# Attention block reworked: additive masks and softmax in PSUM, TensorE transposes of the probabilities, and a new split of the PSUM banks

A Trainium2 kernel in Tile, reviewed for correctness before it was run.

## The reference

~~~python
import jax, jax.numpy as jnp
from jax import lax
import numpy as np
D_MODEL = 1024
BATCH = 1
SEQ = 256
DEPTH = 2
N_MIXERS = 2
HEAD_DIM = 64
N_HEADS = D_MODEL // HEAD_DIM
MIX_WIDTH = N_HEADS * HEAD_DIM
N_KV_A = max(1, N_HEADS // 8)
N_KV_B = max(1, N_HEADS // 4)
WINDOW = 128
MOBA_BLOCK = 256
MOBA_TOPK = 3
MOBA_Q_CHUNK = 16
ROPE_THETA = 10000.0
NORM_EPS = 1e-5
NEG = -1e30
N_LAYERS_A = (DEPTH + 1) // 2
N_LAYERS_B = DEPTH // 2
IN_A = 2 * MIX_WIDTH + 2 * N_KV_A * HEAD_DIM
IN_B = 2 * MIX_WIDTH + 2 * N_KV_B * HEAD_DIM
kernel_name = "hybrid_swa_sink_moba_gated"
def rmsnorm(x, g):
    xf = x.astype(jnp.float32)
    y = xf * lax.rsqrt(jnp.mean(xf * xf, axis=-1, keepdims=True) + NORM_EPS)
    return (y * g.astype(jnp.float32)).astype(x.dtype)
def rope_tables(seq):
    pos = jnp.arange(seq, dtype=jnp.float32)
    inv = ROPE_THETA ** (-jnp.arange(0, HEAD_DIM, 2, dtype=jnp.float32) / HEAD_DIM)
    ang = pos[:, None] * inv[None, :]
    return jnp.cos(ang), jnp.sin(ang)
def apply_rope(x, cos, sin):
    half = HEAD_DIM // 2
    x1, x2 = x[..., :half], x[..., half:]
    c, s = cos[None, :, None, :], sin[None, :, None, :]
    out = jnp.concatenate([x1 * c - x2 * s, x2 * c + x1 * s], axis=-1)
    return out.astype(x.dtype)
def split_proj(h, w_in, n_kv):
    B, S, _ = h.shape
    proj = h @ w_in
    kvw = n_kv * HEAD_DIM
    q = proj[..., :MIX_WIDTH].reshape(B, S, N_HEADS, HEAD_DIM)
    k = proj[..., MIX_WIDTH:MIX_WIDTH + kvw].reshape(B, S, n_kv, HEAD_DIM)
    v = proj[..., MIX_WIDTH + kvw:MIX_WIDTH + 2 * kvw].reshape(B, S, n_kv, HEAD_DIM)
    z = proj[..., MIX_WIDTH + 2 * kvw:]
    return q, k, v, z
def sliding_window_sink_attention(q, k, v, sinks):
    B, S, H, d = q.shape
    kvh = k.shape[2]
    G = H // kvh
    nq = S // WINDOW
    scale = 1.0 / np.sqrt(d)
    qb = q.reshape(B, nq, WINDOW, kvh, G, d)
    pad = ((0, 0), (WINDOW, 0), (0, 0), (0, 0))
    kb = jnp.pad(k, pad).reshape(B, nq + 1, WINDOW, kvh, d)
    vb = jnp.pad(v, pad).reshape(B, nq + 1, WINDOW, kvh, d)
    kband = jnp.concatenate([kb[:, :-1], kb[:, 1:]], axis=2)
    vband = jnp.concatenate([vb[:, :-1], vb[:, 1:]], axis=2)
    s = jnp.einsum('bnikgd,bnjkd->bnkgij', qb, kband).astype(jnp.float32) * scale
    i = jnp.arange(WINDOW)[:, None]
    j = jnp.arange(2 * WINDOW)[None, :]
    band = (j > i) & (j <= i + WINDOW)
    not_pad = (jnp.arange(nq)[:, None, None] > 0) | (j[None] >= WINDOW)
    mask = band[None] & not_pad
    s = jnp.where(mask[None, :, None, None], s, NEG)
    sink = jnp.broadcast_to(sinks.astype(jnp.float32).reshape(kvh, G)[None, None, :, :, None, None],
                            s.shape[:-1] + (1,))
    p = jax.nn.softmax(jnp.concatenate([s, sink], axis=-1), axis=-1)[..., :-1]
    o = jnp.einsum('bnkgij,bnjkd->bnikgd', p.astype(v.dtype), vband)
    return o.reshape(B, S, H, d)
def moba_attention(q, k, v):
    B, S, H, d = q.shape
    kvh = k.shape[2]
    G = H // kvh
    nb = -(-S // MOBA_BLOCK)
    Sp = nb * MOBA_BLOCK
    scale = 1.0 / np.sqrt(d)
    pad = ((0, 0), (0, Sp - S), (0, 0), (0, 0))
    kblk = jnp.pad(k, pad).reshape(B, nb, MOBA_BLOCK, kvh, d).transpose(0, 3, 1, 2, 4)
    vblk = jnp.pad(v, pad).reshape(B, nb, MOBA_BLOCK, kvh, d).transpose(0, 3, 1, 2, 4)
    kmean = jnp.mean(kblk.astype(jnp.float32), axis=3)
    qg = q.reshape(B, S, kvh, G, d)
    gate = jnp.einsum('bskgd,bknd->bskgn', qg.astype(jnp.float32), kmean)
    qblock = jnp.arange(S) // MOBA_BLOCK
    past = jnp.arange(nb)[None, :] < qblock[:, None]
    gate = jnp.where(past[None, :, None, None, :], gate, NEG)
    kk = min(MOBA_TOPK, nb)
    _, idx = lax.top_k(gate, kk)
    nc = S // MOBA_Q_CHUNK
    q_c = qg.reshape(B, nc, MOBA_Q_CHUNK, kvh, G, d).transpose(1, 0, 2, 3, 4, 5)
    idx_c = idx.reshape(B, nc, MOBA_Q_CHUNK, kvh, G, kk).transpose(1, 0, 2, 3, 4, 5)
    bi = jnp.arange(B)[:, None, None, None, None]
    ki = jnp.arange(kvh)[None, None, :, None, None]
    def chunk(args):
        ci, qc, ic = args
        t0 = ci * MOBA_Q_CHUNK
        t = t0 + jnp.arange(MOBA_Q_CHUNK)
        cblk = t0 // MOBA_BLOCK
        ksel = kblk[bi, ki, ic]
        vsel = vblk[bi, ki, ic]
        s_sel = jnp.einsum('bqkgd,bqkgsnd->bqkgsn', qc, ksel).astype(jnp.float32) * scale
        slot_ok = jnp.arange(kk) < cblk
        s_sel = jnp.where(slot_ok[:, None], s_sel, NEG)
        kown = lax.dynamic_index_in_dim(kblk, cblk, axis=2, keepdims=False)
        vown = lax.dynamic_index_in_dim(vblk, cblk, axis=2, keepdims=False)
        s_own = jnp.einsum('bqkgd,bknd->bqkgn', qc, kown).astype(jnp.float32) * scale
        kpos = cblk * MOBA_BLOCK + jnp.arange(MOBA_BLOCK)
        causal = kpos[None, :] <= t[:, None]
        s_own = jnp.where(causal[None, :, None, None, :], s_own, NEG)
        nsel = kk * MOBA_BLOCK
        logits = jnp.concatenate([s_sel.reshape(B, MOBA_Q_CHUNK, kvh, G, nsel), s_own], axis=-1)
        p = jax.nn.softmax(logits, axis=-1).astype(v.dtype)
        o = jnp.einsum('bqkgm,bqkgmd->bqkgd', p[..., :nsel],
                       vsel.reshape(B, MOBA_Q_CHUNK, kvh, G, nsel, d))
        o = o + jnp.einsum('bqkgn,bknd->bqkgd', p[..., nsel:], vown)
        return o
    out = lax.map(chunk, (jnp.arange(nc), q_c, idx_c))
    return out.transpose(1, 0, 2, 3, 4, 5).reshape(B, S, H, d)
def setup_inputs(seed: int = 0) -> dict:
    key = jax.random.key(seed)
    ks = jax.random.split(key, 7)
    x = jax.random.normal(ks[0], (BATCH, SEQ, D_MODEL), jnp.float32)
    norm_g = 1.0 + 0.02 * jax.random.normal(ks[1], (DEPTH, D_MODEL), jnp.float32)
    w_in_a = jax.random.normal(ks[2], (N_LAYERS_A, D_MODEL, IN_A), jnp.float32) * D_MODEL ** -0.5
    sinks_a = jax.random.normal(ks[3], (N_LAYERS_A, N_HEADS), jnp.float32)
    w_in_b = jax.random.normal(ks[4], (N_LAYERS_B, D_MODEL, IN_B), jnp.float32) * D_MODEL ** -0.5
    w_out = jax.random.normal(ks[5], (DEPTH, MIX_WIDTH, D_MODEL), jnp.float32) * MIX_WIDTH ** -0.5
    final_g = 1.0 + 0.02 * jax.random.normal(ks[6], (D_MODEL,), jnp.float32)
    return {"x": x, "norm_g": norm_g, "w_in_a": w_in_a, "sinks_a": sinks_a,
            "w_in_b": w_in_b, "w_out": w_out, "final_g": final_g}
def reference(x, norm_g, w_in_a, sinks_a, w_in_b, w_out, final_g):
    B, S, _ = x.shape
    cos, sin = rope_tables(S)
    h = x
    for i in range(DEPTH):
        hn = rmsnorm(h, norm_g[i])
        j = i // N_MIXERS
        if i % N_MIXERS == 0:
            q, k, v, z = split_proj(hn, w_in_a[j], N_KV_A)
            q, k = apply_rope(q, cos, sin), apply_rope(k, cos, sin)
            o = sliding_window_sink_attention(q, k, v, sinks_a[j])
        else:
            q, k, v, z = split_proj(hn, w_in_b[j], N_KV_B)
            q, k = apply_rope(q, cos, sin), apply_rope(k, cos, sin)
            o = moba_attention(q, k, v)
        o = o.reshape(B, S, MIX_WIDTH) * jax.nn.silu(z)
        h = h + o @ w_out[i]
    return rmsnorm(h, final_g)
_drawn_inputs = setup_inputs
def setup_inputs(seed=0):
    import zlib
    import numpy as np
    out = dict(_drawn_inputs(seed))
    spreads = {}
    factors = {'norm_g': 8.0, 'sinks_a': 3.151, 'final_g': 2.729}
    for name, (base, spread) in spreads.items():
        noise = np.random.default_rng([zlib.crc32(name.encode()), seed]).standard_normal(out[name].shape)
        drawn = base * np.exp(spread * noise) if base else spread * noise
        out[name] = __import__('jax').numpy.asarray(drawn.astype(out[name].dtype))
    for name, factor in factors.items():
        out[name] = (out[name] * factor).astype(out[name].dtype)
    return out
~~~

## The kernel before

This version passed the check below.

~~~python
from contextlib import ExitStack, contextmanager
import numpy as np
import concourse.bass as bass
import concourse.tile as tile
from concourse import mybir
from concourse._compat import with_exitstack
F32 = mybir.dt.float32
F16 = mybir.dt.float16
BF16 = mybir.dt.bfloat16
U32 = mybir.dt.uint32
F32R = mybir.dt.float32r
AF = mybir.ActivationFunctionType
OP = mybir.AluOpType
S, D, H, HD, P = 256, 1024, 16, 64, 128
KT = D // P
T = S // P
TCX = {'schedule_with_timeline_sim': True}
SYNC = mybir.DependencyInfo(mybir.DependencyClass.Sync, mybir.DependencyReason.DATA)
PACE = 2
WPOOL = (6, 7, 8, 9, 10, 12, 13, 16, 17, 19, 20, 22, 23, 24, 25, 28, 30, 31, 34, 36, 38, 39, 41, 42, 43, 44, 46, 47, 48, 51, 53, 54, 55)
PNP = ((0, 0, 1, 0), (0, 0, 1, 1), (0, 1, 0, 1), (0, 1, 1, 0), (0, 1, 1, 1), (1, 0, 0, 0), (1, 0, 1, 0), (1, 1, 1, 0))
PSV = ((0, 0, 1, 0), (0, 0, 1, 1), (0, 1, 0, 1), (0, 1, 1, 0), (1, 1, 1, 0))
PSCALE = 4096.0
RPL = [(0, 1, 0), (0, 1, 1), (1, 'k'), (1, 1, 0), (1, 1, 1)]
BDP = ((1, 1),)
GLP = [(0, 0), (1, 0), (1, 1)]
SZP = [(0, 0), (0, 3), (1, 1)]
NRAW, NHI, NLO = 4, 8, 8
PRI0 = {'tr': -185.1, 'skv': -345.0, 'st': -372.0, 'kv': -93.4, 'sq0': -378.2, 'q0': -54.6, 'sz0': -416.4, 'z0': -41.1, 'a0': -142.2, 'sq1': -73.6, 'q1': -125.3, 'a1': -156.4, 'sz1': -158.0, 'z1': -31.1, 'so0': -360.9, 'o0': 17.2, 'so1': -103.2, 'o1': -39.6, 'r0': -138.0, 'r1': 21.5, 'rk': -107.9, 'p0': -118.5, 'p1': 29.8, 'e0': -99.9, 'e1': -247.7, 'f0': -197.9, 'f1': -254.0}
PRI1 = {'r0': -102.1, 'r1': -128.1, 'tr': 25.5, 'skv': -2.9, 'st': -281.7, 'kv': -97.4, 'sq0': -95.7, 'q0': -83.6, 'sz0': -20.3, 'z0': -7.5, 'a0': -176.2, 'sq1': -58.7, 'q1': -73.4, 'a1': -177.4, 'sz1': -74.6, 'z1': 87.9, 'so0': 80.5, 'o0': -32.3, 'so1': -88.6, 'o1': 91.0, 'rk': -31.6, 'p0': -215.2, 'p1': -14.3, 'e0': -145.1, 'e1': -189.1, 'f0': -90.9, 'f1': -119.3}
NSM, NAB, NPT = 5, 4, 4
NMM, NTR = 4, 1
NW = 9
ORDER = [(0, 0), (1, 0), (1, 1), (0, 1)]
ORDER1 = [(0, 0), (0, 1), (1, 0), (1, 1)]
STEP = 0.1
EPS = 1e-05
NEG = -1e+30
@with_exitstack
def trunk(ctx: ExitStack, tc: tile.TileContext, xT, gf, sinks, consts, wkva, w, out):
    nc = tc.nc
    const = ctx.enter_context(tc.tile_pool(name="const", bufs=1))
    wp = ctx.enter_context(tc.tile_pool(name="wp", bufs=4))
    act = ctx.enter_context(tc.tile_pool(name="act", bufs=1))
    work = ctx.enter_context(tc.tile_pool(name="work", bufs=2))
    psum = ctx.enter_context(tc.tile_pool(name="psum", bufs=2, space=bass.MemoryType.PSUM))
    @contextmanager
    def at(p):
        old = tc.cur_priority
        tc.cur_priority = int(p * 1000)
        yield
        tc.cur_priority = old
    hg = const.tile([P, 2 * KT + KT * S], F32)
    g = hg[:, :2 * KT].rearrange("p (l k) -> p l k", l=2)
    h = hg[:, 2 * KT:].rearrange("p (k s) -> p k s", s=S)
    cst = const.tile([P, 640], F32)
    msk = const.tile([P, 3, P], F32)
    nsink = const.tile([P, H], F32)
    one = const.tile([P, 2], F32)
    warm = const.tile([P, 2], F32)
    wz = const.tile([P, 128], BF16)
    nc.vector.memset(wz, 0.0)
    nc.vector.memset(one, 1.0)
    nc.scalar.activation(warm, one, AF.Exp)
    pw = psum.tile([P, 512], F32, name="mm", bufs=NMM)
    for i in range(NW):
        nc.tensor.matmul(pw, wz, wz[:, :1].to_broadcast([P, 512]), start=True, stop=True)
    nc.vector.tensor_copy(warm, pw[:, :2])
    ident = cst[:, 0:128]
    cs = cst[:, 128:640].rearrange("p (c s) -> p c s", c=2)
    zero, low, below = (msk[:, i] for i in range(3))
    chunks = []
    lastload = [None]
    def load(src, shape, first=None):
        n = src.shape[-1]
        t = []
        for i in range(src.shape[1]):
            r = wp.tile([P, n], F32, name="wraw", bufs=NRAW)
            if first is None:
                lastload[0] = nc.sync.dma_start(r, src[:, i])
            else:
                for a, b in ((2 * i, 2 * i + 1), (2 * i + 1, 2 * i + 2)) if i <= 1 else ((2 * i, 2 * i + 2),):
                    x0 = 2 * KT + a * S if a else 0
                    nc.sync.dma_start(first[:, x0:2 * KT + b * S], xT[:, x0:2 * KT + b * S])
                    for c0, c1 in ((0, 256), (256, 512)) if a == 0 else (((a - 2 * i) * 512, (b - 2 * i) * 512),):
                        nc.sync.dma_start(r[:, c0:c1], src[:, i, c0:c1])
            t.append(r)
        chunks.append((t, shape))
    los = []
    def split(j):
        pieces = []
        for r in chunks[j][0]:
            n = r.shape[-1]
            a = wp.tile([P, n], F32R, name="whi", bufs=NHI)
            b = wp.tile([P, n], F32R, name="wlo", bufs=NLO)
            eng = nc.gpsimd if len(los) in WPOOL else nc.vector
            for c0, c1 in (((0, 256), (256, 512), (512, n)), ((0, 512), (512, n)))[len(los)] if len(los) < 2 else ((0, n),):
                ia = nc.scalar.activation(a[:, c0:c1], r[:, c0:c1], AF.Copy)
                ib = eng.tensor_sub(b[:, c0:c1], r[:, c0:c1], a[:, c0:c1].bitcast(F32))
            if PACE and len(los) >= PACE:
                tc.add_manual_dep(ia.ins, los[-PACE].ins.name, SYNC, reason="pace")
            los.append(ib)
            w = chunks[j][1]
            pieces.append([x.rearrange("p (k n) -> p k n", n=w) for x in (a, b)])
        return pieces
    load(w[0], 512, hg)
    load(wkva, 256)
    nc.sync.dma_start(cst, consts[:, :640])
    nc.sync.dma_start(msk[:, 1:], consts[:, 640:].rearrange("p (k s) -> p k s", s=P))
    nc.sync.dma_start(nsink, sinks)
    for j in range(1, w.shape[0]):
        load(w[j], 256 if j in (1, 2, 3, 7, 8, 9, 10) else 512)
    gfin = wp.tile([P, D], F32, name="wraw", bufs=NRAW)
    nc.sync.dma_start(gfin, gf)
    nc.gpsimd.memset(msk[:, 0], 0.0)
    mhalf = const.tile([P, T], F32)
    nc.vector.memset(mhalf, -0.5)
    sink = const.tile([P, H], F32)
    nc.vector.tensor_copy(sink, nsink)
    nc.vector.tensor_scalar(nsink, sink, -1.0, None, op0=OP.mult)
    acc = {}
    last = [None]
    def quads():
        return act.tile([P, 2, 2, S], F32R, name="quad", bufs=6)
    def split_h(layer, k, hs):
        if k % 2 == 0:
            q = quads()
            hs += [q[:, 0], q[:, 1]]
        hi, lo = hs[k][:, 0], hs[k][:, 1]
        gc = g[:, layer, k:k + 1]
        nc.scalar.activation(hi, h[:, k], AF.Copy, scale=gc)
        nc.vector.scalar_tensor_tensor(lo, h[:, k], gc, hi.bitcast(F32), op0=OP.mult, op1=OP.subtract)
    def square(layer, k):
        q = work.tile([P, S], F32, name="sq", bufs=4)
        if layer == 0 and k % 2 == 0:
            nc.gpsimd.tensor_mul(q, h[:, k], h[:, k])
        else:
            nc.scalar.activation(q, h[:, k], AF.Square)
        if k:
            nc.gpsimd.tensor_add(acc[layer][-1], acc[layer][-1], q)
        else:
            acc.setdefault(layer, []).append(q)
    def stats(layer):
        a = acc[layer]
        ps = psum.tile([P, T, 2], F32, name="tr", bufs=NTR)
        for t in range(T):
            for i in range(len(a)):
                nc.tensor.matmul(ps[:, t], a[i][:, t * P:(t + 1) * P], one, start=i == 0, stop=i == len(a) - 1)
        ms = work.tile([P, T], F32, name="ms")
        nc.vector.tensor_scalar(ms, ps[:, :, 0], 1.0 / D, EPS, op0=OP.mult, op1=OP.add)
        r = work.tile([P, T], F32, name="rstd")
        nc.gpsimd.tensor_tensor(r, ms, mhalf, op=OP.pow)
        pr = psum.tile([P, S], F32, name="tr", bufs=NTR)
        for t in range(T):
            nc.tensor.matmul(pr[:, t * P:(t + 1) * P], r[:, t:t + 1].to_broadcast([P, P]), ident,
                             start=True, stop=True)
        return r, pr
    hs = []
    for k in range(KT):
        split_h(0, k, hs)
    for k in range(KT):
        square(0, k)
    for layer in range(2):
        nkv = 2 if layer == 0 else 4
        per = H // nkv
        if layer == 0:
            jq, jz, jo = [0, 2], [3, 4], [5, 6]
            jkv = 1
        else:
            jkv, jq, jz, jo = 7, [8, 9], [10, 11], [12, 13]
        B = 100 * layer
        PRI = (PRI0, PRI1)[layer]
        def cols(hw, j, k, width):
            if width == 512:
                return [x[:, k % 2, j * P:(j + 1) * P] for x in hw[k // 2]]
            return [x[:, k % 4, j % 2 * P:j % 2 * P + P] for x in hw[j // 2 * 2 + k // 4]]
        def block(ps, hw, j, k, width):
            wh, wl = cols(hw, j, k, width)
            nc.tensor.matmul(ps, wh, hs[k][:, 0], start=k == 0, stop=False)
            nc.tensor.matmul(ps, wh, hs[k][:, 1], start=False, stop=False)
            nc.tensor.matmul(ps, wl, hs[k][:, 0], start=False, stop=k == KT - 1)
        def rope(aps, pool=False):
            n = sum(x.shape[1] for x in aps)
            t1 = work.tile([P, n, S], F32, name="t1")
            t2 = work.tile([P, n, S], F32, name="t2")
            n = 0
            for x in aps:
                m = x.shape[1]
                nc.vector.stream_shuffle(t2[:, n:n + m], x, [(i + 16) % 32 for i in range(32)])
                nc.vector.tensor_mul(t1[:, n:n + m], x, csr[:, 0, None].to_broadcast([P, m, S]))
                n += m
            eng = nc.gpsimd if pool else nc.vector
            eng.tensor_mul(t2, t2, csr[:, 1, None].to_broadcast([P, n, S]))
            eng.tensor_add(t1, t1, t2)
            return t1
        def q_proj(c):
            front = layer == 0 and c == 0
            with at(B + PRI["sq%d" % c]):
                hw = split(jq[c])
            with at(B + PRI["q%d" % c]):
                if front:
                    pq = [psum.tile([P, S], F32, name="mm", bufs=NMM) if i < 2 else psum.tile([P, S], F32, name="sc")
                          for i in range(4)]
                    for k in range(KT):
                        for j in range(4):
                            block(pq[j], hw, j, k, 512)
                    return [[x[:, None] for x in pq[:2]], [x[:, None] for x in pq[2:]]]
                r = []
                for u in range(2):
                    ps = psum.tile([P, 2, S], F32, name="mm", bufs=NMM)
                    for j in range(2):
                        for k in range(KT):
                            block(ps[:, j], hw, 2 * u + j, k, 256)
                    r.append([ps])
                return r
        pq = q_proj(0) if layer == 0 else None
        with at(B + PRI["skv"]):
            if layer == 0:
                hw = split(jkv)
            else:
                with tc.issue_after(last[0].ins):
                    hw = split(jkv)
        tc.cur_priority = int(1000 * (B + PRI["kv"]))
        pk = psum.tile([P, 2, S], F32, name="mm", bufs=NMM)
        for j in range(2):
            for k in range(KT):
                block(pk[:, j], hw, j, k, 256 if layer == 0 else 512)
        if layer == 1:
            pv = psum.tile([P, T, nkv * HD], F32, name="mm", bufs=NMM)
            for t in range(T):
                for k in range(KT):
                    xh, xl = hs[k][:, 0, t * P:(t + 1) * P], hs[k][:, 1, t * P:(t + 1) * P]
                    hi, lo = (x[:, k % 2, 2 * P:] for x in hw[k // 2])
                    nc.tensor.matmul(pv[:, t], xh, hi, start=k == 0, stop=False)
                    nc.tensor.matmul(pv[:, t], xh, lo, start=False, stop=False)
                    nc.tensor.matmul(pv[:, t], xl, hi, start=False, stop=k == KT - 1)
        with at(B + PRI["st"]):
            rstd, pr = stats(layer)
            csr = work.tile([P, 2, S], F32, name="csr", bufs=1)
            nc.vector.tensor_mul(csr, cs, pr[:, None].to_broadcast([P, 2, S]))
            rh = work.tile([P, S], F32, name="rh", bufs=1)
            nc.vector.tensor_scalar(rh, pr, 0.5, None, op0=OP.mult)
        def q_part(c, pq):
            qs = act.tile([P, 8, S], F32R, name="qs", bufs=2)
            for u in range(2):
                q = rope(pq[u], (layer, c, u) in RPL)
                with at(B + PRI["p%d" % c]):
                    for i in range(2):
                        a, b = slice(64 * i, 64 * i + 64), slice(64 - 64 * i, 128 - 64 * i)
                        hi, lo = qs[a, 4 * u + i:4 * u + 4:2], qs[b, 4 * u + i:4 * u + 4:2]
                        nc.scalar.activation(hi, q[a], AF.Copy)
                        nc.vector.tensor_sub(lo, q[a], hi.bitcast(F32))
            return qs
        if layer == 0:
            with at(B + PRI["r0"]):
                qs0 = q_part(0, pq)
        vs = act.tile([P, T, nkv, HD], F32, name="vs")
        ks = act.tile([P, nkv, 2, S], F32R, name="ks")
        tc.cur_priority = int(1000 * (B + PRI["rk"]))
        kr = rope([pk[:, :nkv // 2]], (layer, "k") in RPL)
        for i in range(2):
            a, b = slice(64 * i, 64 * i + 64), slice(64 - 64 * i, 128 - 64 * i)
            nc.scalar.activation(ks[a, i::2, i], kr[a], AF.Copy)
            nc.scalar.activation(ks[b, i::2, 1 - i], kr[a], AF.Copy)
            nc.vector.tensor_sub(ks[b, i::2, i], kr[a], ks[a, i::2, i].bitcast(F32))
            nc.vector.tensor_sub(ks[a, i::2, 1 - i], kr[a], ks[a, i::2, i].bitcast(F32))
        if layer == 0:
            vt = work.tile([P, S], F32, name="vt", bufs=1)
            nc.scalar.activation(vt, pk[:, 1], AF.Copy)
            pv = psum.tile([P, T, P], F32, name="tr", bufs=NTR)
            for t in range(T):
                nc.tensor.transpose(pv[:, t], vt[:, t * P:(t + 1) * P], ident)
        for t in range(T):
            nc.scalar.activation(vs[:, t], pv[:, t].rearrange("p (n d) -> p n d", d=HD), AF.Copy,
                                 scale=rstd[:, t:t + 1])
        gt = {}
        sz = act.tile([P, KT, S], F32, name="sz")
        def attn(c, b, u, qs):
            band = layer == 0 and b == 1
            wide = layer == 1 and b == 1
            nh, nk = (2, S) if wide else (4, P)
            groups = range(4 // nh)
            h0 = 8 * c + 4 * u
            mx = work.tile([P, 4], F32, name="mx", bufs=4)
            nm = work.tile([P, 4], F32, name="nm", bufs=4)
            rs = work.tile([P, 4], F32, name="rs", bufs=4)
            sms = [work.tile([P, nh, nk], F32, name="sm", bufs=NSM) for _ in groups]
            for n0 in range(0, 4, 2):
                sc = psum.tile([P, 2, S], F32, name="sc")
                for n in range(n0, n0 + 2):
                    qh, kv = qs[:, 4 * u + n, b * P:(b + 1) * P], (h0 + n) // per
                    if b == 0:
                        nc.tensor.matmul(sc[:, n - n0].rearrange("p (f s) -> p f s", f=2), qh, ks[:, kv, :, :P],
                                         start=True, stop=True)
                        continue
                    for f in range(2):
                        nc.tensor.matmul(sc[:, n - n0], qh, ks[:, kv, f], start=f == 0, stop=f == 1)
                two = [P, 2, P]
                if band:
                    nc.vector.copy_predicated(sc[:, :, P:], low.bitcast(U32)[:, None].to_broadcast(two), sc[:, :, :P])
                if b == 0:
                    nc.vector.tensor_add(sms[0][:, n0:n0 + 2], sc[:, :, P:], low[:, None].to_broadcast(two))
                for n in range(n0, n0 + 2):
                    o = sms[n // nh][:, n % nh]
                    a, m = sc[:, n - n0, :nk], o
                    if band:
                        a, m = sc[:, n - n0, P:], zero
                    elif b == 1:
                        m = msk[:, :2].rearrange("p k s -> p (k s)")
                    nc.vector.tensor_tensor_reduce(out=o, in0=a, in1=m, scale=1.0, scalar=-3e38, op0=OP.add,
                                                   op1=OP.max, accum_out=mx[:, n:n + 1])
            if layer == 0:
                es = work.tile([P, 4], F32, name="es", bufs=4)
                nc.vector.scalar_tensor_tensor(nm, mx, -0.125, nsink[:, h0:h0 + 4], op0=OP.mult, op1=OP.min)
                nc.vector.tensor_add(es, nm, sink[:, h0:h0 + 4])
                nc.scalar.activation(es, es, AF.Exp)
            else:
                nc.vector.tensor_scalar(nm, mx, -0.125, None, op0=OP.mult)
            for n in range(4):
                o = sms[n // nh][:, n % nh]
                nc.scalar.activation(o, o, AF.Exp, bias=nm[:, n:n + 1], scale=0.125, accum_out=rs[:, n:n + 1])
            if layer == 0:
                nc.vector.tensor_add(rs, rs, es)
            ri = work.tile([P, 4], F32, name="ri", bufs=4)
            nc.vector.reciprocal(ri, rs)
            nc.vector.tensor_scalar(ri, ri, PSCALE, None, op0=OP.mult)
            pool = (layer, c, b, u) in PNP
            po = psum.tile([P, 2, P], F32, name="o", bufs=1)
            for g in groups:
                sm = sms[g]
                ab = work.tile([P, 2, nh, nk], F16, name="ab", bufs=NAB)
                if pool:
                    nc.gpsimd.tensor_mul(sm, sm, ri[:, nh * g:nh * g + nh, None].to_broadcast([P, nh, nk]))
                    nc.scalar.activation(ab[:, 0], sm, AF.Copy)
                    nc.vector.tensor_sub(ab[:, 1], sm, ab[:, 0])
                else:
                    for n in range(nh):
                        r = ri[:, nh * g + n:nh * g + n + 1]
                        nc.scalar.activation(ab[:, 0, n], sm[:, n], AF.Copy, scale=r)
                        nc.vector.scalar_tensor_tensor(ab[:, 1, n], sm[:, n], r, ab[:, 0, n], op0=OP.mult, op1=OP.subtract)
                abT = work.tile([P, 2, nh, nk // P, P], F16, name="abT", bufs=NAB)
                nc.sync.dma_start(abT.rearrange("p a n k s -> p (a n k) s"), ab.rearrange("p a n k -> p (a n k)"),
                                  transpose=True)
                p = work.tile([P, nh, nk // P, P], F32, name="pT", bufs=NPT)
                (nc.vector if (layer, c, b, u) in PSV else nc.gpsimd).tensor_add(p, abT[:, 0], abT[:, 1])
                pT = [p[:, :, kt] for kt in range(nk // P)]
                if band:
                    p1 = work.tile([P, 4, P], F32, name="pT", bufs=NPT)
                    eng = nc.gpsimd if (c, u) in BDP else nc.vector
                    eng.tensor_mul(p1, pT[0], below[:, None].to_broadcast([P, 4, P]))
                    eng.tensor_sub(pT[0], pT[0], p1)
                    pT = [p1, pT[0]]
                for kt in range(b + 1):
                    for par in range(2):
                        nc.tensor.matmul(po[64 * par:64 * par + 64, g:g + nh // 2], vs[:, kt, h0 // per],
                                         pT[kt][:, par::2], start=kt == 0, stop=kt == b)
            if (c, u) not in gt:
                gt[c, u] = quads()
            sl = slice(b * P, (b + 1) * P)
            gf = work.tile([P, 2, P], F32, name="gf")
            nc.vector.scalar_tensor_tensor(gf, po, 1.0 / PSCALE, sz[:, 4 * c + 2 * u:4 * c + 2 * u + 2, sl],
                                           op0=OP.mult, op1=OP.mult)
            gh, gl = gt[c, u][:, :, 0, sl], gt[c, u][:, :, 1, sl]
            last[0] = nc.scalar.activation(gh, gf, AF.Copy)
            (nc.gpsimd if (c, u) in GLP else nc.vector).tensor_sub(gl, gf, gh.bitcast(F32))
        def zproj(c):
            with at(B + PRI["sz%d" % c]):
                hw = split(jz[c])
            with at(B + PRI["z%d" % c]):
                for f in range(4):
                    ps = psum.tile([P, S], F32, name="mm", bufs=NMM)
                    for k in range(KT):
                        c0 = f % 2 * P
                        wh, wl = (x[:, k % 4, c0:c0 + P] for x in hw[f // 2 * 2 + k // 4])
                        nc.tensor.matmul(ps, wh, hs[k][:, 0], start=k == 0, stop=False)
                        nc.tensor.matmul(ps, wh, hs[k][:, 1], start=False, stop=False)
                        nc.tensor.matmul(ps, wl, hs[k][:, 0], start=False, stop=k == KT - 1)
                    with at(B + PRI["e%d" % c]):
                        z = work.tile([P, S], F32, name="z")
                        th = work.tile([P, S], F32, name="th")
                        nc.vector.tensor_mul(z, ps, rh)
                        nc.scalar.activation(th, z, AF.Tanh)
                        if (c, f) in SZP:
                            nc.gpsimd.tensor_mul(th, th, z)
                            nc.gpsimd.tensor_add(sz[:, 4 * c + f], th, z)
                        else:
                            nc.vector.scalar_tensor_tensor(sz[:, 4 * c + f], th, 1.0, z, op0=OP.add, op1=OP.mult)
        def outp_t(c, final):
            with at(B + PRI["so%d" % c]):
                hw = split(jo[c])
            with at(B + PRI["o%d" % c]):
                for dt in range(KT):
                    ps = psum.tile([P, S], F32, name="mm", bufs=NMM)
                    c0 = (dt % 4) * P
                    for k in range(4):
                        wh, wl = (x[:, k % 2, c0:c0 + P] for x in hw[dt // 4 * 2 + k // 2])
                        gh, gl = gt[c, k // 2][:, k % 2, 0], gt[c, k // 2][:, k % 2, 1]
                        nc.tensor.matmul(ps, wh, gh, start=k == 0, stop=False)
                        nc.tensor.matmul(ps, wh, gl, start=False, stop=False)
                        nc.tensor.matmul(ps, wl, gh, start=False, stop=k == 3)
                    with at(B + PRI["f%d" % c]):
                        nc.vector.tensor_add(h[:, dt], h[:, dt], ps)
                        if final:
                            split_h(1, dt, nhs)
                            square(1, dt)
        def to_rows():
            with at(B + PRI["tr"]):
                for t in range(T):
                    for i in range(2):
                        pt = psum.tile([P, 4, P], F32, name="tr", bufs=NTR)
                        sl = h[:, 4 * i:4 * i + 4, t * P:(t + 1) * P]
                        for k in range(4):
                            nc.tensor.transpose(pt[:, k], sl[:, k], ident)
                        nc.scalar.activation(sl, pt, AF.Copy)
        def outp_r(c, final):
            with at(B + PRI["so%d" % c]):
                hw = split(jo[c])
            with at(B + PRI["o%d" % c]):
                for t in range(T):
                    tok = slice(t * P, (t + 1) * P)
                    cols = [(0, 512), (512, 512)]
                    if final and t == 1:
                        cols = [(0, 512), (512, 256), (768, 256)]
                    st = work.tile([P, 4], F32, name="st")
                    if final:
                        hf = act.tile([P, 2, 2, P], F32, name="hf", tag="quad", bufs=6)
                        gk = gfin.rearrange("p (k s) -> p k s", s=P)
                    for j, (c0, n) in enumerate(cols):
                        ps = psum.tile([P, n], F32, name="mm", bufs=NMM)
                        for k in range(4):
                            wh, wl = (x[:, k % 2, c0 % 512:c0 % 512 + n] for x in hw[c0 // 512 * 2 + k // 2])
                            gh, gl = gt[c, k // 2][:, k % 2, 0, tok], gt[c, k // 2][:, k % 2, 1, tok]
                            nc.tensor.matmul(ps, gh, wh, start=k == 0, stop=False)
                            nc.tensor.matmul(ps, gh, wl, start=False, stop=False)
                            nc.tensor.matmul(ps, gl, wh, start=False, stop=k == 3)
                        hv = h[:, c0 // P:(c0 + n) // P, tok]
                        nc.vector.tensor_add(hv, hv, ps.rearrange("p (k s) -> p k s", s=P))
                        if final:
                            sq = work.tile([P, 512], F32, name="t2")[:, :n].rearrange("p (k s) -> p k s", s=P)
                            if j < len(cols) - 1:
                                nc.scalar.activation(sq, hv, AF.Square, scale=1.0 / 32.0, accum_out=st[:, j:j + 1])
                            if j == len(cols) - 2:
                                if j:
                                    nc.vector.tensor_add(st[:, 0:1], st[:, 0:1], st[:, 1:2])
                                nc.vector.tensor_scalar(st[:, 0:1], st[:, 0:1], EPS, None, op0=OP.add)
                            if j == len(cols) - 1:
                                nc.vector.tensor_tensor_reduce(out=sq, in0=hv, in1=hv, scale=1.0 / D, scalar=st[:, 0:1],
                                                               op0=OP.mult, op1=OP.add, accum_out=st[:, 2:3])
                            if c0 % 512 == 0:
                                nc.gpsimd.tensor_mul(hf[:, c0 // 512], hv[:, :2], gk[:, c0 // P:c0 // P + 2])
                    if final:
                        ms = work.tile([P, 2], F32, name="ms")
                        nc.gpsimd.tensor_tensor(ms[:, 1:], st[:, 2:3], mhalf[:, :1], op=OP.pow)
                        o = act.tile([P, 8, P], F32, name="of", tag="quad", bufs=6)
                        for i in range(2):
                            nc.scalar.activation(o[:, 4 * i:4 * i + 2], hf[:, i], AF.Copy, scale=ms[:, 1:])
                            nc.vector.scalar_tensor_tensor(o[:, 4 * i + 2:4 * i + 4], h[:, 4 * i + 2:4 * i + 4, tok],
                                                           ms[:, 1:], gk[:, 4 * i + 2:4 * i + 4], op0=OP.mult, op1=OP.mult)
                            nc.sync.dma_start(out[tok, 512 * i:512 * i + 512],
                                              o[:, 4 * i:4 * i + 4].rearrange("p k s -> p (k s)"))
        def attn_c(c, qs):
            for i, (b, u) in enumerate(ORDER if c == 0 else ORDER1):
                with at(B + PRI["a%d" % c] + STEP * i):
                    attn(c, b, u, qs)
        nhs = []
        if layer == 1:
            with at(B + PRI["r0"]):
                qs0 = q_part(0, q_proj(0))
        with at(B + PRI["r1"]):
            qs1 = q_part(1, q_proj(1))
        zproj(0)
        attn_c(0, qs0)
        zproj(1)
        attn_c(1, qs1)
        if layer == 0:
            outp_t(0, False)
            outp_t(1, True)
        else:
            to_rows()
            outp_r(0, False)
            outp_r(1, True)
        hs = nhs
def _constants():
    pos = np.arange(S, dtype=np.float32)
    inv = (10000.0 ** (-np.arange(0, HD, 2) / HD)).astype(np.float32)
    ang = pos[:, None] * inv[None, :]
    lane = np.arange(P) % 32
    f = np.arange(P) // 32 % 2 * 16 + lane % 16
    c, s = np.cos(ang)[:, f], np.where(lane < 16, -1, 1) * np.sin(ang)[:, f]
    tab = np.concatenate([c.T, s.T], 1)
    i = np.arange(P)[:, None]
    j = np.arange(P)[None, :]
    low = np.where(j <= i, 0.0, NEG)
    return np.concatenate([np.eye(P), tab, low, i > j], 1).astype(np.float32)
def kernel(x, norm_g, w_in_a, sinks_a, w_in_b, w_out, final_g):
    import concourse.bacc as bacc
    from concourse.bass_utils import run_bass_kernel_spmd
    def pack(a):
        return a.reshape(4, 2, P, -1, 512).transpose(3, 2, 0, 1, 4).reshape(-1, P, 4, 1024)
    def pack_z(a):
        return a.reshape(2, 4, P, 2, 2, 256).transpose(3, 2, 4, 0, 1, 5).reshape(2, P, 4, 1024)
    def pack_out(a):
        return a.reshape(2, 2, 2, P, 2, 512).transpose(0, 3, 4, 1, 2, 5).reshape(2, P, 4, 1024)
    def heads(q, z):
        return np.concatenate([pack_z(q), pack_z(z)])
    def lanes(a):
        return a.reshape(D, -1, 2, 2, 16).swapaxes(2, 3).reshape(a.shape)
    x, norm_g, w_in_a, sinks_a, w_in_b, w_out, final_g = map(
        np.asarray, (x, norm_g, w_in_a, sinks_a, w_in_b, w_out, final_g))
    wa, wb = w_in_a[0], w_in_b[0]
    wkva = np.concatenate([lanes(wa[:, 1024:1152]), wa[:, 1152:1280]], 1)
    wkvb = np.concatenate([lanes(wb[:, 1024:1280]), wb[:, 1280:1536]], 1)
    arrays = {
        "xT": np.concatenate([norm_g.reshape(2 * KT, P).T, x[0].T.reshape(KT, P, S).transpose(1, 0, 2).reshape(P, -1)], 1),
        "gf": np.broadcast_to(final_g, (P, D)),
        "sinks": np.broadcast_to(sinks_a, (P, H)),
        "consts": _constants(),
        "wkva": wkva.reshape(2, 4, P, 256).transpose(2, 0, 1, 3).reshape(P, 2, 1024),
        "w": np.concatenate([pack(lanes(wa[:, :512])), heads(lanes(wa[:, :1024]), wa[:, 1280:])[1:], pack_out(w_out[0]),
                             pack(wkvb), heads(lanes(wb[:, :1024]), wb[:, 1536:]), pack_out(w_out[1])]),
    }
    arrays = {k: np.ascontiguousarray(v) for k, v in arrays.items()}
    nc = bacc.Bacc("TRN2", target_bir_lowering=False, num_devices=1)
    args = [nc.dram_tensor(k, v.shape, mybir.dt.from_np(v.dtype), kind="ExternalInput").ap()
            for k, v in arrays.items()]
    args.append(nc.dram_tensor("out", (S, D), F32, kind="ExternalOutput").ap())
    with tile.TileContext(nc, **TCX) as tc:
        trunk(tc, *args)
    r = run_bass_kernel_spmd(nc, [arrays], core_ids=[0])
    return r.results[0]["out"][None]
~~~

## The change

The attention inner block is simplified. A bf16 identity matmul seeds each score bank with the additive mask, and the f32r query-key products accumulate on top. The maximum and the exponential then read PSUM directly, so the masked copies in SBUF disappear. The 1/8 scale moves into the key split. The scaled fp16 hi/lo split and DMA transpose give way to fp32 TensorE transposes, with the banks shared out as three for `mm`, two for `tr`, two for `sc` and one for `o`.

~~~diff
--- before.py
+++ after.py
@@ -4,11 +4,9 @@
 import concourse.tile as tile
 from concourse import mybir
 from concourse._compat import with_exitstack
 F32 = mybir.dt.float32
-F16 = mybir.dt.float16
 BF16 = mybir.dt.bfloat16
-U32 = mybir.dt.uint32
 F32R = mybir.dt.float32r
 AF = mybir.ActivationFunctionType
 OP = mybir.AluOpType
 S, D, H, HD, P = 256, 1024, 16, 64, 128
@@ -17,28 +15,24 @@
 TCX = {'schedule_with_timeline_sim': True}
 SYNC = mybir.DependencyInfo(mybir.DependencyClass.Sync, mybir.DependencyReason.DATA)
 PACE = 2
 WPOOL = (6, 7, 8, 9, 10, 12, 13, 16, 17, 19, 20, 22, 23, 24, 25, 28, 30, 31, 34, 36, 38, 39, 41, 42, 43, 44, 46, 47, 48, 51, 53, 54, 55)
-PNP = ((0, 0, 1, 0), (0, 0, 1, 1), (0, 1, 0, 1), (0, 1, 1, 0), (0, 1, 1, 1), (1, 0, 0, 0), (1, 0, 1, 0), (1, 1, 1, 0))
-PSV = ((0, 0, 1, 0), (0, 0, 1, 1), (0, 1, 0, 1), (0, 1, 1, 0), (1, 1, 1, 0))
-PSCALE = 4096.0
 RPL = [(0, 1, 0), (0, 1, 1), (1, 'k'), (1, 1, 0), (1, 1, 1)]
-BDP = ((1, 1),)
 GLP = [(0, 0), (1, 0), (1, 1)]
 SZP = [(0, 0), (0, 3), (1, 1)]
 NRAW, NHI, NLO = 4, 8, 8
 PRI0 = {'tr': -185.1, 'skv': -345.0, 'st': -372.0, 'kv': -93.4, 'sq0': -378.2, 'q0': -54.6, 'sz0': -416.4, 'z0': -41.1, 'a0': -142.2, 'sq1': -73.6, 'q1': -125.3, 'a1': -156.4, 'sz1': -158.0, 'z1': -31.1, 'so0': -360.9, 'o0': 17.2, 'so1': -103.2, 'o1': -39.6, 'r0': -138.0, 'r1': 21.5, 'rk': -107.9, 'p0': -118.5, 'p1': 29.8, 'e0': -99.9, 'e1': -247.7, 'f0': -197.9, 'f1': -254.0}
 PRI1 = {'r0': -102.1, 'r1': -128.1, 'tr': 25.5, 'skv': -2.9, 'st': -281.7, 'kv': -97.4, 'sq0': -95.7, 'q0': -83.6, 'sz0': -20.3, 'z0': -7.5, 'a0': -176.2, 'sq1': -58.7, 'q1': -73.4, 'a1': -177.4, 'sz1': -74.6, 'z1': 87.9, 'so0': 80.5, 'o0': -32.3, 'so1': -88.6, 'o1': 91.0, 'rk': -31.6, 'p0': -215.2, 'p1': -14.3, 'e0': -145.1, 'e1': -189.1, 'f0': -90.9, 'f1': -119.3}
-NSM, NAB, NPT = 5, 4, 4
-NMM, NTR = 4, 1
+NPT = 3
+NMM, NTR, NSC = 3, 2, 2
 NW = 9
 ORDER = [(0, 0), (1, 0), (1, 1), (0, 1)]
 ORDER1 = [(0, 0), (0, 1), (1, 0), (1, 1)]
 STEP = 0.1
 EPS = 1e-05
 NEG = -1e+30
 @with_exitstack
-def trunk(ctx: ExitStack, tc: tile.TileContext, xT, gf, sinks, consts, wkva, w, out):
+def trunk(ctx: ExitStack, tc: tile.TileContext, xT, gf, sinks, consts, masks, wkva, w, out):
     nc = tc.nc
     const = ctx.enter_context(tc.tile_pool(name="const", bufs=1))
     wp = ctx.enter_context(tc.tile_pool(name="wp", bufs=4))
     act = ctx.enter_context(tc.tile_pool(name="act", bufs=1))
@@ -53,9 +47,9 @@
     hg = const.tile([P, 2 * KT + KT * S], F32)
     g = hg[:, :2 * KT].rearrange("p (l k) -> p l k", l=2)
     h = hg[:, 2 * KT:].rearrange("p (k s) -> p k s", s=S)
     cst = const.tile([P, 640], F32)
-    msk = const.tile([P, 3, P], F32)
+    mkb = const.tile([P, 5, P], BF16)
     nsink = const.tile([P, H], F32)
     one = const.tile([P, 2], F32)
     warm = const.tile([P, 2], F32)
     wz = const.tile([P, 128], BF16)
@@ -67,9 +61,8 @@
         nc.tensor.matmul(pw, wz, wz[:, :1].to_broadcast([P, 512]), start=True, stop=True)
     nc.vector.tensor_copy(warm, pw[:, :2])
     ident = cst[:, 0:128]
     cs = cst[:, 128:640].rearrange("p (c s) -> p c s", c=2)
-    zero, low, below = (msk[:, i] for i in range(3))
     chunks = []
     lastload = [None]
     def load(src, shape, first=None):
         n = src.shape[-1]
@@ -104,16 +97,15 @@
             pieces.append([x.rearrange("p (k n) -> p k n", n=w) for x in (a, b)])
         return pieces
     load(w[0], 512, hg)
     load(wkva, 256)
-    nc.sync.dma_start(cst, consts[:, :640])
-    nc.sync.dma_start(msk[:, 1:], consts[:, 640:].rearrange("p (k s) -> p k s", s=P))
+    nc.sync.dma_start(cst, consts)
+    nc.sync.dma_start(mkb, masks.rearrange("p (k s) -> p k s", s=P))
     nc.sync.dma_start(nsink, sinks)
     for j in range(1, w.shape[0]):
         load(w[j], 256 if j in (1, 2, 3, 7, 8, 9, 10) else 512)
     gfin = wp.tile([P, D], F32, name="wraw", bufs=NRAW)
     nc.sync.dma_start(gfin, gf)
-    nc.gpsimd.memset(msk[:, 0], 0.0)
     mhalf = const.tile([P, T], F32)
     nc.vector.memset(mhalf, -0.5)
     sink = const.tile([P, H], F32)
     nc.vector.tensor_copy(sink, nsink)
@@ -198,9 +190,9 @@
             with at(B + PRI["sq%d" % c]):
                 hw = split(jq[c])
             with at(B + PRI["q%d" % c]):
                 if front:
-                    pq = [psum.tile([P, S], F32, name="mm", bufs=NMM) if i < 2 else psum.tile([P, S], F32, name="sc")
+                    pq = [psum.tile([P, S], F32, name="mm", bufs=NMM) if i < 2 else psum.tile([P, S], F32, name="sc", bufs=NSC)
                           for i in range(4)]
                     for k in range(KT):
                         for j in range(4):
                             block(pq[j], hw, j, k, 512)
@@ -259,12 +251,12 @@
         tc.cur_priority = int(1000 * (B + PRI["rk"]))
         kr = rope([pk[:, :nkv // 2]], (layer, "k") in RPL)
         for i in range(2):
             a, b = slice(64 * i, 64 * i + 64), slice(64 - 64 * i, 128 - 64 * i)
-            nc.scalar.activation(ks[a, i::2, i], kr[a], AF.Copy)
-            nc.scalar.activation(ks[b, i::2, 1 - i], kr[a], AF.Copy)
-            nc.vector.tensor_sub(ks[b, i::2, i], kr[a], ks[a, i::2, i].bitcast(F32))
-            nc.vector.tensor_sub(ks[a, i::2, 1 - i], kr[a], ks[a, i::2, i].bitcast(F32))
+            nc.scalar.activation(ks[a, i::2, i], kr[a], AF.Copy, scale=0.125)
+            nc.scalar.activation(ks[b, i::2, 1 - i], kr[a], AF.Copy, scale=0.125)
+            for lo in (ks[b, i::2, i], ks[a, i::2, 1 - i]):
+                nc.vector.scalar_tensor_tensor(lo, kr[a], 0.125, ks[a, i::2, i].bitcast(F32), op0=OP.mult, op1=OP.subtract)
         if layer == 0:
             vt = work.tile([P, S], F32, name="vt", bufs=1)
             nc.scalar.activation(vt, pk[:, 1], AF.Copy)
             pv = psum.tile([P, T, P], F32, name="tr", bufs=NTR)
@@ -275,92 +267,58 @@
                                  scale=rstd[:, t:t + 1])
         gt = {}
         sz = act.tile([P, KT, S], F32, name="sz")
         def attn(c, b, u, qs):
-            band = layer == 0 and b == 1
-            wide = layer == 1 and b == 1
-            nh, nk = (2, S) if wide else (4, P)
-            groups = range(4 // nh)
+            nk = (b + 1) * P
+            nh = 512 // nk
             h0 = 8 * c + 4 * u
-            mx = work.tile([P, 4], F32, name="mx", bufs=4)
+            if b == 0:
+                mask = mkb[:, 2:3]
+            else:
+                mask = mkb[:, 1:3] if layer == 0 else mkb[:, 3:5]
+            mask = mask.rearrange("p k s -> p (k s)")
             nm = work.tile([P, 4], F32, name="nm", bufs=4)
             rs = work.tile([P, 4], F32, name="rs", bufs=4)
-            sms = [work.tile([P, nh, nk], F32, name="sm", bufs=NSM) for _ in groups]
-            for n0 in range(0, 4, 2):
-                sc = psum.tile([P, 2, S], F32, name="sc")
-                for n in range(n0, n0 + 2):
+            ri = work.tile([P, 4], F32, name="ri", bufs=4)
+            p = work.tile([P, 4, nk], F32, name="pb" if b else "pa", bufs=2)
+            scs = []
+            for n0 in range(0, 4, nh):
+                sc = psum.tile([P, nh, nk], F32, name="sc", bufs=NSC)
+                nc.tensor.matmul(sc, mkb[:, 0], mask[:, None].to_broadcast([P, nh, nk]), start=True, stop=False)
+                for n in range(n0, n0 + nh):
                     qh, kv = qs[:, 4 * u + n, b * P:(b + 1) * P], (h0 + n) // per
-                    if b == 0:
-                        nc.tensor.matmul(sc[:, n - n0].rearrange("p (f s) -> p f s", f=2), qh, ks[:, kv, :, :P],
-                                         start=True, stop=True)
-                        continue
                     for f in range(2):
-                        nc.tensor.matmul(sc[:, n - n0], qh, ks[:, kv, f], start=f == 0, stop=f == 1)
-                two = [P, 2, P]
-                if band:
-                    nc.vector.copy_predicated(sc[:, :, P:], low.bitcast(U32)[:, None].to_broadcast(two), sc[:, :, :P])
-                if b == 0:
-                    nc.vector.tensor_add(sms[0][:, n0:n0 + 2], sc[:, :, P:], low[:, None].to_broadcast(two))
-                for n in range(n0, n0 + 2):
-                    o = sms[n // nh][:, n % nh]
-                    a, m = sc[:, n - n0, :nk], o
-                    if band:
-                        a, m = sc[:, n - n0, P:], zero
-                    elif b == 1:
-                        m = msk[:, :2].rearrange("p k s -> p (k s)")
-                    nc.vector.tensor_tensor_reduce(out=o, in0=a, in1=m, scale=1.0, scalar=-3e38, op0=OP.add,
-                                                   op1=OP.max, accum_out=mx[:, n:n + 1])
+                        nc.tensor.matmul(sc[:, n - n0], qh, ks[:, kv, f, :nk], start=False,
+                                         stop=n == n0 + nh - 1 and f == 1)
+                nc.vector.tensor_reduce(nm[:, n0:n0 + nh], sc, axis=mybir.AxisListType.X, op=OP.max, negate=True)
+                scs += [sc[:, n] for n in range(nh)]
             if layer == 0:
                 es = work.tile([P, 4], F32, name="es", bufs=4)
-                nc.vector.scalar_tensor_tensor(nm, mx, -0.125, nsink[:, h0:h0 + 4], op0=OP.mult, op1=OP.min)
+                nc.vector.tensor_tensor(nm, nm, nsink[:, h0:h0 + 4], op=OP.min)
                 nc.vector.tensor_add(es, nm, sink[:, h0:h0 + 4])
                 nc.scalar.activation(es, es, AF.Exp)
-            else:
-                nc.vector.tensor_scalar(nm, mx, -0.125, None, op0=OP.mult)
             for n in range(4):
-                o = sms[n // nh][:, n % nh]
-                nc.scalar.activation(o, o, AF.Exp, bias=nm[:, n:n + 1], scale=0.125, accum_out=rs[:, n:n + 1])
+                nc.scalar.activation(p[:, n], scs[n], AF.Exp, bias=nm[:, n:n + 1], accum_out=rs[:, n:n + 1])
             if layer == 0:
                 nc.vector.tensor_add(rs, rs, es)
-            ri = work.tile([P, 4], F32, name="ri", bufs=4)
             nc.vector.reciprocal(ri, rs)
-            nc.vector.tensor_scalar(ri, ri, PSCALE, None, op0=OP.mult)
-            pool = (layer, c, b, u) in PNP
+            for n in range(4):
+                nc.vector.tensor_scalar(p[:, n], p[:, n], ri[:, n:n + 1], None, op0=OP.mult)
             po = psum.tile([P, 2, P], F32, name="o", bufs=1)
-            for g in groups:
-                sm = sms[g]
-                ab = work.tile([P, 2, nh, nk], F16, name="ab", bufs=NAB)
-                if pool:
-                    nc.gpsimd.tensor_mul(sm, sm, ri[:, nh * g:nh * g + nh, None].to_broadcast([P, nh, nk]))
-                    nc.scalar.activation(ab[:, 0], sm, AF.Copy)
-                    nc.vector.tensor_sub(ab[:, 1], sm, ab[:, 0])
-                else:
-                    for n in range(nh):
-                        r = ri[:, nh * g + n:nh * g + n + 1]
-                        nc.scalar.activation(ab[:, 0, n], sm[:, n], AF.Copy, scale=r)
-                        nc.vector.scalar_tensor_tensor(ab[:, 1, n], sm[:, n], r, ab[:, 0, n], op0=OP.mult, op1=OP.subtract)
-                abT = work.tile([P, 2, nh, nk // P, P], F16, name="abT", bufs=NAB)
-                nc.sync.dma_start(abT.rearrange("p a n k s -> p (a n k) s"), ab.rearrange("p a n k -> p (a n k)"),
-                                  transpose=True)
-                p = work.tile([P, nh, nk // P, P], F32, name="pT", bufs=NPT)
-                (nc.vector if (layer, c, b, u) in PSV else nc.gpsimd).tensor_add(p, abT[:, 0], abT[:, 1])
-                pT = [p[:, :, kt] for kt in range(nk // P)]
-                if band:
-                    p1 = work.tile([P, 4, P], F32, name="pT", bufs=NPT)
-                    eng = nc.gpsimd if (c, u) in BDP else nc.vector
-                    eng.tensor_mul(p1, pT[0], below[:, None].to_broadcast([P, 4, P]))
-                    eng.tensor_sub(pT[0], pT[0], p1)
-                    pT = [p1, pT[0]]
-                for kt in range(b + 1):
-                    for par in range(2):
-                        nc.tensor.matmul(po[64 * par:64 * par + 64, g:g + nh // 2], vs[:, kt, h0 // per],
-                                         pT[kt][:, par::2], start=kt == 0, stop=kt == b)
+            for kt in range(b + 1):
+                pt = psum.tile([P, 4, P], F32, name="tr", bufs=NTR)
+                for n in range(4):
+                    nc.tensor.transpose(pt[:, n], p[:, n, kt * P:(kt + 1) * P], ident)
+                pT = work.tile([P, 4, P], F32, name="pT", bufs=NPT)
+                nc.scalar.activation(pT, pt, AF.Copy)
+                for par in range(2):
+                    nc.tensor.matmul(po[64 * par:64 * par + 64], vs[:, kt, h0 // per], pT[:, par::2],
+                                     start=kt == 0, stop=kt == b)
             if (c, u) not in gt:
                 gt[c, u] = quads()
             sl = slice(b * P, (b + 1) * P)
             gf = work.tile([P, 2, P], F32, name="gf")
-            nc.vector.scalar_tensor_tensor(gf, po, 1.0 / PSCALE, sz[:, 4 * c + 2 * u:4 * c + 2 * u + 2, sl],
-                                           op0=OP.mult, op1=OP.mult)
+            nc.vector.tensor_mul(gf, po, sz[:, 4 * c + 2 * u:4 * c + 2 * u + 2, sl])
             gh, gl = gt[c, u][:, :, 0, sl], gt[c, u][:, :, 1, sl]
             last[0] = nc.scalar.activation(gh, gf, AF.Copy)
             (nc.gpsimd if (c, u) in GLP else nc.vector).tensor_sub(gl, gf, gh.bitcast(F32))
         def zproj(c):
@@ -487,12 +445,15 @@
     lane = np.arange(P) % 32
     f = np.arange(P) // 32 % 2 * 16 + lane % 16
     c, s = np.cos(ang)[:, f], np.where(lane < 16, -1, 1) * np.sin(ang)[:, f]
     tab = np.concatenate([c.T, s.T], 1)
+    return np.concatenate([np.eye(P), tab], 1).astype(np.float32)
+def _masks():
+    import ml_dtypes
     i = np.arange(P)[:, None]
     j = np.arange(P)[None, :]
-    low = np.where(j <= i, 0.0, NEG)
-    return np.concatenate([np.eye(P), tab, low, i > j], 1).astype(np.float32)
+    low, up = np.where(j <= i, 0.0, NEG), np.where(j > i, 0.0, NEG)
+    return np.concatenate([np.eye(P), up, low, np.zeros((P, P)), low], 1).astype(ml_dtypes.bfloat16)
 def kernel(x, norm_g, w_in_a, sinks_a, w_in_b, w_out, final_g):
     import concourse.bacc as bacc
     from concourse.bass_utils import run_bass_kernel_spmd
     def pack(a):
@@ -514,8 +475,9 @@
         "xT": np.concatenate([norm_g.reshape(2 * KT, P).T, x[0].T.reshape(KT, P, S).transpose(1, 0, 2).reshape(P, -1)], 1),
         "gf": np.broadcast_to(final_g, (P, D)),
         "sinks": np.broadcast_to(sinks_a, (P, H)),
         "consts": _constants(),
+        "masks": _masks(),
         "wkva": wkva.reshape(2, 4, P, 256).transpose(2, 0, 1, 3).reshape(P, 2, 1024),
         "w": np.concatenate([pack(lanes(wa[:, :512])), heads(lanes(wa[:, :1024]), wa[:, 1280:])[1:], pack_out(w_out[0]),
                              pack(wkvb), heads(lanes(wb[:, :1024]), wb[:, 1536:]), pack_out(w_out[1])]),
     }
~~~

## The check

The check is the build for the chip, then a run in the instruction-level simulator with its race detector on. The run must end, and the outputs must be finite and agree with the reference within bounds. The ways it can end:

A. it passes
B. a data race: two accesses to the same memory (SBUF, PSUM or DRAM) that nothing orders, a PSUM bank conflict among them
C. a semaphore race: a wait that different increments can meet, or an increment or clear that is not ordered with a wait and can change what the wait sees
D. deadlock or hang: instructions wait on each other for ever, whether the build finds the cycle, the simulator stops, or the run times out
E. NaN or inf turns up in an output or on the way
F. wrong values: finite, but they differ from the reference by more than the check allows
G. a read of memory that was never written or still holds another tile's data, or an access out of bounds
H. the build refuses the kernel: no space, an operand or instruction that the hardware rules do not allow, or a check of the builder such as low-precision accumulation
I. the chip stops the program with an error

## The review, before the run

**PSUM space.** The banks are `mm` 3, `tr` 2, `sc` 2 and `o` 1, which makes eight. Every new tile fits in one bank: `sc` holds `nh * nk = 512` fp32 in both cases, and `pt` is `[P, 4, P]`.

**Accumulation in `sc`.** The mask matmul has `start=True` and covers all 512 columns on all 128 partitions, so every written bit is set. All query-key matmuls use `start=False` and add. No second `start` falls in that bank while the group is open. `stop` comes once, on the last head with `f == 1`. The PSUM page of the Trainium skill says that the stop flag has no effect on the chip, so its narrower footprint costs nothing there. A builder check on accumulation groups would care most about this line. The bank-wide group is opened once and closed once, which is consistent. Mixing bf16 and f32r matmuls is harmless, because accumulation is fp32.

**Slots of `sc`.** With `b == 1` in layer 0, both score tiles stay live until the exponentials, because `nm` needs both reductions. Two slots are exactly enough, and the exponentials need no further `sc` tile. The front `pq[2:]` tiles are freed by `rope`, which depends only on `stats`.

**Three `mm` slots.** In layer 0, `pq[0]`, `pq[1]` and `pk` fill them. Each is released through `csr`, which needs only `tr` tiles. In layer 1, `pk`, `pv` and the first query tile fill them, and the second query tile waits for one. `pk` is released by `rope` after `stats(1)`, and `pv` by the copy into `vs`. Neither waits for a later `mm` tile, so there is no cycle.

**`tr`, `pT`, `o`.** The chain is `pt`, `pT`, `po`, `gf`. `po` has one slot, freed by `gf`, which needs `sz` from a `zproj` placed earlier in the code. Layer 0's `pt` tiles precede `stats(1)` in code order. No cycle appears. `po` starts are on quadrants 0–1 and 2–3 separately, so neither clears the other's bits between `kt` 0 and 1.

**Masks.** `mkb` holds eye, up, low, zero, low. With the identity as stationary operand, row `i` of the mask reaches query `i`.
- `b == 0` takes slot 2, which is causal.
- Layer 0 with `b == 1` takes slots 1–2: `j > i` in the earlier block, `j <= i` in the current one. This matches the band.
- Layer 1 with `b == 1` takes slots 3–4. At S = 256 there is one MoBA block and no selected slot, so plain causal is right.

-1e30 is finite in bf16, and 0 × -1e30 is zero, so no NaN arises.

**Softmax.** The reduction with `negate=True` gives -max; `min` with `nsink` gives -max(max, sink). Exponents are at most zero up to rounding. The sum is close to 1 or more, because the maximum or the sink contributes exp(0). Whether `tensor_reduce` takes `negate` and applies it to the result is an API assumption.

**Key scale.** Both high copies use `scale=0.125`, and both low parts compute `0.125 * kr - hi`. The factor is a power of two, so the hi/lo sum is unchanged. The exponential no longer carries 0.125, so the scale is applied once. Both SBUF inputs start at the partitions of `a`.

**Probabilities.** `PSCALE` is gone from both `ri` and `gf`. fp32 transposes with `ident` were already used for `vt` and `h`. `pT[:, par::2]` puts heads `par` and `par + 2` into the two columns of `po`, matching `sz`. Precision should not fall relative to the fp16 pair.

**Leftovers and inputs.** No use of `msk`, `low`, `below`, `F16`, `U32`, `PNP`, `PSV` or `BDP` remains. The `masks` position in the argument list matches the dict order. `consts` is now 640 wide, the same as `cst`. SBUF use falls.

**Engines.** GpSimd never touches PSUM. Tile orders the DVE, ACT and PE accesses to the reused banks. The DMA transposes are gone, and with them any question of transpose streams.

**Least trusted.** The `sc` group with its single `stop`, then the `negate` argument.

A 87%, B 1%, C 1%, D 3%, E 1%, F 3%, G 1%, H 3%, I 0%.
Forecast: A.

## The result

The version passed the check. It also gave the right result on a Trainium2 chip.

## Why

The version passed the check and gave the right result on a Trainium2 chip. No run with a part left out is shown, so the slips below are reasoned from the code and were not run.

**Mask and scores in one group.** The mask matmul covers all 512 columns of the `sc` bank with `start=True, stop=False`. Each query-key matmul overlaps it and uses `start=False`, so it is a later write to the same bytes and adds to the mask. The heads use disjoint columns, so their order among themselves does not matter to the sums. On the chip, had the old `start=f == 0` stayed, each head's first product would have overwritten its mask and exposed every future key. The Trainium skill's page "PSUM — Partial Sum Buffer" adds that such a start clears the bits of the whole bank on the quadrants it writes, so a start inside an open group does harm beyond its own columns.

**Two score slots.** For `b == 1`, `nh` is 2 and the `n0` loop makes two `sc` tiles. In layer 0 the `min` with `nsink` reads all four columns of `nm`, so it needs both reductions, and every exponential follows it. The first tile therefore stays held until the second is written and reduced. `NSC` of 2 is exactly enough. With one slot, the first write of the second tile would wait for the first tile's exponentials, which come later in the code and need the second tile's reduction. For `b == 0` there is one tile.

**Three `mm` slots instead of four.** In layer 0, `pq[0]`, `pq[1]` and `pk` fill them. Their releases go through `rope`, which needs `csr` and so, of PSUM, only `tr` tiles, and for `pk` also through the `vt` copy, which needs no other PSUM tile. In layer 1, `pk` and `pv` take two, and the query tiles share what is left. No holder needs a later `mm` tile. The total is 3 + 2 + 2 + 1 = 8 banks, with none spare.

**Key scale.** With this layout, for even heads `f == 0` gives the hi·hi and lo·lo products and `f == 1` the cross products, and for odd heads the two are swapped, so the sum is q times (hi + lo). Both high copies use `scale=0.125`, and each low part is `0.125 * kr - hi`. Scaling the high parts alone would have restored the unscaled key in the sum and made the logits eight times too large.

**Negated maximum.** `negate=True` must act on the result. Had it negated the input first, a row with a masked key would have had a bias near +1e30 in layer 1, and the exponential would have overflowed. The finite, correct output speaks against that reading.

**Removed factor.** `PSCALE` left both the reciprocal and the `gf` step. Keeping just one of them would have left an error of a factor of 4096.

**Transposes.** Four fp32 transposes into one `[P, 4, P]` tile with `ident` already occur in `to_rows`, which passed. The chain is `pt`, the `pT` copy, the `po` matmul, `gf`. `gf` needs `sz`, which comes from a `zproj` earlier in the code. In `po` the two `par` starts lie on different partition halves, so neither disturbs the other between `kt` 0 and 1.

The evidence does not settle the numerical margin, the schedule actually chosen, or whether another schedule would show a problem. It also does not show whether the builder inspects where `stop` falls.

## On a chip

A simulator pass alone would leave open whether engines really stay apart on one PSUM bank and quadrant, and whether the written-bits behave per quadrant as the "PSUM — Partial Sum Buffer" page of the Trainium skill measured them. Here the chip run also came out right, but it is one reported result and does not show how much margin there is.

## The review in hindsight

The forecast of A was right. The deciding step was the treatment of the `sc` bank: one `start`, no second start in the open group, and every later product adding. The slot count "Two slots are exactly enough" closed the most likely deadlock, and the 0.125 and `PSCALE` factors were each followed to both of their ends.

Two places were thinner than they looked. The `pa` and `pb` tags with two slots each, and `pT` cut to three, were covered only by "No cycle appears". A count would have closed them: `p` is freed by its transposes, those need only `tr` slots, the `pT` copies release `pt`, the `po` matmuls release `pT`, and the one `po` slot waits only for the `gf` of an earlier block. "SBUF use falls" was stated without numbers. Per partition, `sm`, `ab`, `abT` and the old `pT` took 10 + 8 + 8 + 8 KiB; the new `pa`, `pb` and `pT` take 4 + 8 + 6.

The `negate` argument was fairly left as an assumption. No line of the kernel before the change uses it, so of the evidence shown only the run supports it.

## What to carry to other kernels

When a mask or bias is moved into a PSUM accumulation group, check that in each bank and quadrant exactly one start falls while the group is open, that it comes first, and that every later matmul of the group uses `start=False`. When slots are cut, find for each tag the tiles that must be alive together, and see that its slots hold them all and that no holder's release needs a later tile of the same tag beyond those, directly or through the slots of another tag. When a scale factor moves, follow it to every place that carried it before, both halves of a hi/lo split included.
